# Rescheduling in the first projection and the delta output: where the gate-sum matmuls sit in the tile stream, and where ScalarE splits the next weight slab

A Trainium2 kernel in raw Bass, reviewed for correctness before it was run.

## The reference

~~~python
import jax, jax.numpy as jnp
from jax import lax
import numpy as np
import math
D_MODEL = 1024
BATCH = 1
SEQ = 512
DEPTH = 1
SB_HEADS = 8
SB_HEAD_DIM = 64
SB_WIDTH = SB_HEADS * SB_HEAD_DIM
SB_BLOCK = 128
GDN_HEADS = 4
GDN_HEAD_DIM = 128
GDN_WIDTH = GDN_HEADS * GDN_HEAD_DIM
GDN_CHUNK = 64
CONV_K = 4
EPS = 1e-6
SPLIT_SIZES = (3 * SB_WIDTH, SB_WIDTH, 3 * GDN_WIDTH, GDN_WIDTH, GDN_HEADS, GDN_HEADS, D_MODEL, D_MODEL)
N_IN = 3 * SB_WIDTH + SB_WIDTH + 3 * GDN_WIDTH + GDN_WIDTH + 2 * GDN_HEADS + 2 * D_MODEL
def rms_norm(x, w):
    xf = x.astype(jnp.float32)
    y = xf * lax.rsqrt(jnp.mean(xf * xf, axis=-1, keepdims=True) + EPS)
    return (y * w.astype(jnp.float32)).astype(x.dtype)
def l2_normalize(x):
    return x * lax.rsqrt(jnp.sum(x * x, axis=-1, keepdims=True) + EPS)
def split_heads(t, n_heads, head_dim):
    b, s, _ = t.shape
    return t.reshape(b, s, n_heads, head_dim).transpose(0, 2, 1, 3)
def merge_heads(t):
    b, h, s, d = t.shape
    return t.transpose(0, 2, 1, 3).reshape(b, s, h * d)
def stick_breaking_attention(q, k, v):
    seq = q.shape[2]
    scale = SB_HEAD_DIM ** -0.5
    outs = []
    for blk in range(seq // SB_BLOCK):
        t0 = blk * SB_BLOCK
        t1 = t0 + SB_BLOCK
        qb = q[:, :, t0:t1].astype(jnp.float32)
        kb = k[:, :, :t1].astype(jnp.float32)
        vb = v[:, :, :t1].astype(jnp.float32)
        z = jnp.einsum('bhqd,bhkd->bhqk', qb, kb) * scale
        q_pos = t0 + jnp.arange(SB_BLOCK)[:, None]
        k_pos = jnp.arange(t1)[None, :]
        causal = k_pos < q_pos
        log_keep = jnp.where(causal, -jax.nn.softplus(z), 0.0)
        suffix = lax.cumsum(log_keep, axis=3, reverse=True) - log_keep
        log_a = jax.nn.log_sigmoid(z) + suffix
        a = jnp.where(causal, jnp.exp(log_a), 0.0)
        outs.append(jnp.einsum('bhqk,bhkd->bhqd', a, vb))
    return jnp.concatenate(outs, axis=2).astype(q.dtype)
def causal_depthwise_conv(x, w):
    channels = x.shape[-1]
    return lax.conv_general_dilated(
        x, w[:, None, :].astype(x.dtype), window_strides=(1,), padding=[(CONV_K - 1, 0)],
        dimension_numbers=('NWC', 'WIO', 'NWC'), feature_group_count=channels)
def gated_delta_rule_chunked(q, k, v, g, beta):
    b, h, seq, dk = q.shape
    dv = v.shape[-1]
    c = GDN_CHUNK
    n = seq // c
    q = q * dk ** -0.5
    q = q.reshape(b, h, n, c, dk)
    k = k.reshape(b, h, n, c, dk)
    v = v.reshape(b, h, n, c, dv)
    beta = beta.reshape(b, h, n, c)
    g = jnp.cumsum(g.reshape(b, h, n, c), axis=-1)
    idx = jnp.arange(c)
    lower_incl = idx[:, None] >= idx[None, :]
    strict = idx[:, None] > idx[None, :]
    decay = jnp.exp(jnp.where(lower_incl, g[..., :, None] - g[..., None, :], -jnp.inf))
    kk = jnp.einsum('bhnid,bhnjd->bhnij', k, k)
    m = jnp.where(strict, beta[..., :, None] * kk * decay, 0.0)
    rhs = jnp.concatenate([v * beta[..., None], k * (beta * jnp.exp(g))[..., None]], axis=-1)
    sol = lax.linalg.triangular_solve(m, rhs, left_side=True, lower=True, unit_diagonal=True)
    u = sol[..., :dv]
    w = sol[..., dv:]
    intra = jnp.where(lower_incl, jnp.einsum('bhnid,bhnjd->bhnij', q, k) * decay, 0.0)
    def step(state, inp):
        q_c, k_c, u_c, w_c, g_c, intra_c = inp
        v_new = u_c - jnp.einsum('bhcd,bhde->bhce', w_c, state)
        o = (jnp.einsum('bhcd,bhde->bhce', q_c * jnp.exp(g_c)[..., None], state)
             + jnp.einsum('bhij,bhje->bhie', intra_c, v_new))
        g_last = g_c[..., -1:]
        state = (state * jnp.exp(g_last)[..., None]
                 + jnp.einsum('bhcd,bhce->bhde', k_c * jnp.exp(g_last - g_c)[..., None], v_new))
        return state, o
    chunk_first = lambda t: jnp.moveaxis(t, 2, 0)
    xs = tuple(chunk_first(t) for t in (q, k, u, w, g, intra))
    state0 = jnp.zeros((b, h, dk, dv), jnp.float32)
    _, o = lax.scan(step, state0, xs)
    return jnp.moveaxis(o, 0, 2).reshape(b, h, seq, dv)
def hybrid_layer(x, pre_w, post_w, w_in, conv_w, a_log, dt_bias, gdn_norm_w,
                 w_branch_sb, w_branch_gdn, w_out):
    f32 = jnp.float32
    h = rms_norm(x, pre_w)
    proj = h @ w_in
    points = [int(p) for p in np.cumsum(SPLIT_SIZES)[:-1]]
    sb_qkv, sb_gate, gdn_qkv, gdn_gate, gdn_a, gdn_b, merge_sb, merge_gdn = jnp.split(proj, points, axis=-1)
    q_sb, k_sb, v_sb = [split_heads(t, SB_HEADS, SB_HEAD_DIM) for t in jnp.split(sb_qkv, 3, axis=-1)]
    o_sb = merge_heads(stick_breaking_attention(q_sb, k_sb, v_sb)) * jax.nn.silu(sb_gate)
    gdn_qkv = jax.nn.silu(causal_depthwise_conv(gdn_qkv, conv_w))
    q_g, k_g, v_g = [split_heads(t, GDN_HEADS, GDN_HEAD_DIM).astype(f32) for t in jnp.split(gdn_qkv, 3, axis=-1)]
    q_g = l2_normalize(q_g)
    k_g = l2_normalize(k_g)
    g = (-jnp.exp(a_log.astype(f32)) * jax.nn.softplus(gdn_a.astype(f32) + dt_bias.astype(f32))).transpose(0, 2, 1)
    beta = jax.nn.sigmoid(gdn_b.astype(f32)).transpose(0, 2, 1)
    o_g = gated_delta_rule_chunked(q_g, k_g, v_g, g, beta)
    o_g = merge_heads(rms_norm(o_g, gdn_norm_w)).astype(x.dtype) * jax.nn.silu(gdn_gate)
    merged = (jax.nn.sigmoid(merge_sb) * (o_sb @ w_branch_sb)
              + jax.nn.sigmoid(merge_gdn) * (o_g @ w_branch_gdn))
    y = merged @ w_out
    return x + rms_norm(y, post_w)
def first_inputs(seed: int = 0) -> dict:
    key = jax.random.key(seed)
    ks = jax.random.split(key, 12)
    f32 = jnp.float32
    def normal(k, shape, scale):
        return jax.random.normal(k, shape, f32) * scale
    x = normal(ks[0], (BATCH, SEQ, D_MODEL), 1.0)
    pre_norm_w = 1.0 + normal(ks[1], (DEPTH, D_MODEL), 0.05)
    post_norm_w = 1.0 + normal(ks[2], (DEPTH, D_MODEL), 0.05)
    w_in = normal(ks[3], (DEPTH, D_MODEL, N_IN), D_MODEL ** -0.5)
    conv_w = normal(ks[4], (DEPTH, CONV_K, 3 * GDN_WIDTH), CONV_K ** -0.5)
    a_log = jnp.log(jax.random.uniform(ks[5], (DEPTH, GDN_HEADS), f32, minval=0.5, maxval=16.0))
    dt = jnp.exp(jax.random.uniform(ks[6], (DEPTH, GDN_HEADS), f32,
                                    minval=math_log(0.001), maxval=math_log(0.1)))
    dt_bias = dt + jnp.log(-jnp.expm1(-dt))
    gdn_norm_w = 1.0 + normal(ks[7], (DEPTH, GDN_HEAD_DIM), 0.05)
    w_branch_sb = normal(ks[8], (DEPTH, SB_WIDTH, D_MODEL), SB_WIDTH ** -0.5)
    w_branch_gdn = normal(ks[9], (DEPTH, GDN_WIDTH, D_MODEL), GDN_WIDTH ** -0.5)
    w_out = normal(ks[10], (DEPTH, D_MODEL, D_MODEL), D_MODEL ** -0.5)
    return {"x": x, "pre_norm_w": pre_norm_w, "post_norm_w": post_norm_w, "w_in": w_in,
            "conv_w": conv_w, "a_log": a_log, "dt_bias": dt_bias, "gdn_norm_w": gdn_norm_w,
            "w_branch_sb": w_branch_sb, "w_branch_gdn": w_branch_gdn, "w_out": w_out}
def math_log(v):
    return float(np.log(v))
def first_block(x, pre_norm_w, post_norm_w, w_in, conv_w, a_log, dt_bias, gdn_norm_w,
              w_branch_sb, w_branch_gdn, w_out):
    for layer in range(DEPTH):
        x = hybrid_layer(x, pre_norm_w[layer], post_norm_w[layer], w_in[layer], conv_w[layer],
                         a_log[layer], dt_bias[layer], gdn_norm_w[layer],
                         w_branch_sb[layer], w_branch_gdn[layer], w_out[layer])
    return x
DIFF_HEADS = 4
DIFF_HEAD_DIM = 64
DIFF_WIDTH = DIFF_HEADS * 2 * DIFF_HEAD_DIM
FOX_HEADS = 8
FOX_HEAD_DIM = 64
FOX_WIDTH = FOX_HEADS * FOX_HEAD_DIM
MIX_WIDTH = DIFF_WIDTH + FOX_WIDTH
IN_COLS = 3 * DIFF_WIDTH + 3 * FOX_WIDTH + FOX_HEADS
D_FF = 4 * D_MODEL
N_BUCKETS = 32
MAX_DISTANCE = 128
Q_BLOCK = 128
NEG = -1e30
def rmsnorm(x, g):
    xf = x.astype(jnp.float32)
    y = xf * lax.rsqrt(jnp.mean(xf * xf, axis=-1, keepdims=True) + EPS)
    return (y * g.astype(jnp.float32)).astype(x.dtype)
def t5_bucket(dist):
    max_exact = N_BUCKETS // 2
    d = jnp.maximum(dist, 1).astype(jnp.float32)
    large = max_exact + (jnp.log(d / max_exact) / math.log(MAX_DISTANCE / max_exact)
                         * (N_BUCKETS - max_exact))
    large = jnp.minimum(large.astype(jnp.int32), N_BUCKETS - 1)
    return jnp.where(dist < max_exact, dist, large)
def token_mixer(h, w_in, b_f, lam_q1, lam_k1, lam_q2, lam_k2, subln_g, rel_bias, lambda_init):
    B, S, _ = h.shape
    proj = h @ w_in
    o = 0
    dq = proj[..., o:o + DIFF_WIDTH].reshape(B, S, 2 * DIFF_HEADS, DIFF_HEAD_DIM); o += DIFF_WIDTH
    dk = proj[..., o:o + DIFF_WIDTH].reshape(B, S, 2 * DIFF_HEADS, DIFF_HEAD_DIM); o += DIFF_WIDTH
    dv = proj[..., o:o + DIFF_WIDTH].reshape(B, S, DIFF_HEADS, 2 * DIFF_HEAD_DIM); o += DIFF_WIDTH
    fq = proj[..., o:o + FOX_WIDTH].reshape(B, S, FOX_HEADS, FOX_HEAD_DIM); o += FOX_WIDTH
    fk = proj[..., o:o + FOX_WIDTH].reshape(B, S, FOX_HEADS, FOX_HEAD_DIM); o += FOX_WIDTH
    fv = proj[..., o:o + FOX_WIDTH].reshape(B, S, FOX_HEADS, FOX_HEAD_DIM); o += FOX_WIDTH
    f_logit = proj[..., o:o + FOX_HEADS].astype(jnp.float32) + b_f.astype(jnp.float32)
    cum = jnp.cumsum(jax.nn.log_sigmoid(f_logit), axis=1)
    cum_k = jnp.transpose(cum, (0, 2, 1))
    lam = (jnp.exp(jnp.sum(lam_q1.astype(jnp.float32) * lam_k1.astype(jnp.float32)))
           - jnp.exp(jnp.sum(lam_q2.astype(jnp.float32) * lam_k2.astype(jnp.float32)))
           + lambda_init)
    dist_bias = rel_bias[t5_bucket(jnp.arange(S))]
    kpos = jnp.arange(S)
    nb = S // Q_BLOCK
    def to_blocks(a):
        return jnp.swapaxes(a.reshape(B, nb, Q_BLOCK, *a.shape[2:]), 0, 1)
    def block(args):
        i, qd, qf, cq = args
        qpos = i * Q_BLOCK + jnp.arange(Q_BLOCK)
        rel = qpos[:, None] - kpos[None, :]
        causal = rel >= 0
        sd = jnp.einsum('bqhd,bkhd->bhqk', qd, dk).astype(jnp.float32) * (DIFF_HEAD_DIM ** -0.5)
        bias = jnp.transpose(dist_bias[jnp.maximum(rel, 0)], (2, 0, 1)).astype(jnp.float32)
        sd = sd.reshape(B, DIFF_HEADS, 2, Q_BLOCK, S) + bias[:, None]
        pd = jax.nn.softmax(jnp.where(causal, sd, NEG), axis=-1)
        ad = pd[:, :, 0] - lam * pd[:, :, 1]
        od = jnp.einsum('bhqk,bkhe->bqhe', ad.astype(dv.dtype), dv)
        od = rmsnorm(od, subln_g) * (1.0 - lambda_init)
        sf = jnp.einsum('bqhd,bkhd->bhqk', qf, fk).astype(jnp.float32) * (FOX_HEAD_DIM ** -0.5)
        sf = sf + jnp.transpose(cq, (0, 2, 1))[..., :, None] - cum_k[..., None, :]
        pf = jax.nn.softmax(jnp.where(causal, sf, NEG), axis=-1)
        of = jnp.einsum('bhqk,bkhd->bqhd', pf.astype(fv.dtype), fv)
        return jnp.concatenate([od.reshape(B, Q_BLOCK, DIFF_WIDTH),
                                of.reshape(B, Q_BLOCK, FOX_WIDTH)], axis=-1)
    out = lax.map(block, (jnp.arange(nb), to_blocks(dq), to_blocks(fq), to_blocks(cum)))
    return jnp.swapaxes(out, 0, 1).reshape(B, S, MIX_WIDTH)
def second_inputs(seed: int = 0) -> dict:
    key = jax.random.key(seed)
    ks = jax.random.split(key, 20)
    f32 = jnp.float32
    nrm = lambda k, shape, s: jax.random.normal(k, shape, f32) * s
    return {
        "x": jax.random.normal(ks[0], (BATCH, SEQ, D_MODEL), f32),
        "ln_attn_pre": 1.0 + nrm(ks[1], (DEPTH, D_MODEL), 0.05),
        "w_in": nrm(ks[2], (DEPTH, D_MODEL, IN_COLS), D_MODEL ** -0.5),
        "b_f": 2.0 + nrm(ks[3], (DEPTH, FOX_HEADS), 0.1),
        "lam_q1": nrm(ks[4], (DEPTH, DIFF_HEAD_DIM), 0.1),
        "lam_k1": nrm(ks[5], (DEPTH, DIFF_HEAD_DIM), 0.1),
        "lam_q2": nrm(ks[6], (DEPTH, DIFF_HEAD_DIM), 0.1),
        "lam_k2": nrm(ks[7], (DEPTH, DIFF_HEAD_DIM), 0.1),
        "subln_g": 1.0 + nrm(ks[8], (DEPTH, 2 * DIFF_HEAD_DIM), 0.05),
        "rel_bias": nrm(ks[9], (N_BUCKETS, DIFF_HEADS), 0.5),
        "w_out": nrm(ks[10], (DEPTH, MIX_WIDTH, D_MODEL), MIX_WIDTH ** -0.5),
        "ln_attn_post": 1.0 + nrm(ks[11], (DEPTH, D_MODEL), 0.05),
        "ln_mlp_pre": 1.0 + nrm(ks[12], (DEPTH, D_MODEL), 0.05),
        "w_up": nrm(ks[13], (DEPTH, D_MODEL, D_FF), D_MODEL ** -0.5),
        "w_down": nrm(ks[14], (DEPTH, D_FF, D_MODEL), D_FF ** -0.5),
        "ln_mlp_post": 1.0 + nrm(ks[15], (DEPTH, D_MODEL), 0.05),
    }
def second_block(x, ln_attn_pre, w_in, b_f, lam_q1, lam_k1, lam_q2, lam_k2, subln_g, rel_bias,
              w_out, ln_attn_post, ln_mlp_pre, w_up, w_down, ln_mlp_post):
    for l in range(DEPTH):
        lambda_init = 0.8 - 0.6 * math.exp(-0.3 * l)
        h = rmsnorm(x, ln_attn_pre[l])
        mix = token_mixer(h, w_in[l], b_f[l], lam_q1[l], lam_k1[l], lam_q2[l], lam_k2[l],
                          subln_g[l], rel_bias, lambda_init)
        x = x + rmsnorm(mix @ w_out[l], ln_attn_post[l])
        h = rmsnorm(x, ln_mlp_pre[l])
        u = jnp.square(jax.nn.relu(h @ w_up[l]))
        x = x + rmsnorm(u @ w_down[l], ln_mlp_post[l])
    return x
def setup_inputs(seed=0):
    out = dict(first_inputs(seed))
    for name, value in second_inputs(seed + 1).items():
        if name != "x":
            out[name + "_2"] = value
    return out
def reference(
    x, pre_norm_w, post_norm_w, w_in, conv_w, a_log, dt_bias, gdn_norm_w, w_branch_sb,
    w_branch_gdn, w_out, ln_attn_pre_2, w_in_2, b_f_2, lam_q1_2, lam_k1_2, lam_q2_2, lam_k2_2,
    subln_g_2, rel_bias_2, w_out_2, ln_attn_post_2, ln_mlp_pre_2, w_up_2, w_down_2,
    ln_mlp_post_2,
):
    x = first_block(
        x, pre_norm_w, post_norm_w, w_in, conv_w, a_log, dt_bias, gdn_norm_w, w_branch_sb,
        w_branch_gdn, w_out,
    )
    return second_block(
        x, ln_attn_pre_2, w_in_2, b_f_2, lam_q1_2, lam_k1_2, lam_q2_2, lam_k2_2, subln_g_2,
        rel_bias_2, w_out_2, ln_attn_post_2, ln_mlp_pre_2, w_up_2, w_down_2, ln_mlp_post_2,
    )
_drawn_inputs = setup_inputs
def setup_inputs(seed=0):
    import zlib
    import numpy as np
    out = dict(_drawn_inputs(seed))
    spreads = {}
    factors = {'b_f_2': 39.216, 'lam_q1_2': 26.158, 'lam_k1_2': 2.782, 'lam_q2_2': 8.0, 'lam_k2_2': 8.0}
    for name, (base, spread) in spreads.items():
        noise = np.random.default_rng([zlib.crc32(name.encode()), seed]).standard_normal(out[name].shape)
        drawn = base * np.exp(spread * noise) if base else spread * noise
        out[name] = __import__('jax').numpy.asarray(drawn.astype(out[name].dtype))
    for name, factor in factors.items():
        out[name] = (out[name] * factor).astype(out[name].dtype)
    return out
~~~

## The kernel before

This version passed the check below.

Parts that the change does not touch are left out, as marked.

~~~python
import numpy as np
import concourse.bass as bass
from concourse import mybir
F32 = mybir.dt.float32
F32R = mybir.dt.float32r
BF16 = mybir.dt.bfloat16
ALU = mybir.AluOpType
ACT = mybir.ActivationFunctionType
AXX = mybir.AxisListType.X
P = 128
T, D = 512, 1024
NT, KT = T // P, D // P
KB = 1024
EPS = 1e-6
NEG = -1e30
LAM_INIT = 0.8 - 0.6 * float(np.exp(-0.3 * 0))
MATS = ["ident", "upper", "after", "ones", "causal", "ahead", "eye32", "block32"]
BLOCK = 16
LEVELS = (4, 5, 6)
HALF = T // 2
NORM_BANKS = (((4, 5, 6, 7), (4, 5, 6, 7)), ((4, 5, 0, 1), (6, 7, 2, 3)), ((4, 5, 0, 1), (6, 7, 2, 3)))
FIRST_BANKS = ((2, 3, 0, 1), (4, 5, 0, 1), (4, 5, 0, 1))
def tile_bank(r, tile):
    return FIRST_BANKS[r][tile] if tile < 4 else tile % 2
SLABS_A = 0
SLABS_MERGE = 32
SLABS_BRANCH = 48
SLABS_OUT = 56
SLABS_B = 64
SLABS_OUT2 = 88
SLABS_UP = 96
SLABS_DOWN = 128
SLABS_END = 160
A_COLS = [2048, 2560, 3072, 0, 512, 1024, 1536, 3584]
B_COLS = [0, 512, 1024, 1536, 2048, 2560]
MERGE0 = 4104
OUT2_K = (0, 4, 2, 6)
PARTS = ((0, 0), (0, 1), (1, 0))
# ... lines 39 to 44 left out
FARTHEST = int(bucket(np.array([255]))[0])
def shape_constants():
    p, f = np.arange(P)[:, None], np.arange(P)[None, :]
    mats = {
        "ident": p == f, "upper": p <= f, "after": p > f, "ones": np.ones((P, P)), "causal": np.where(f > p, NEG, 0.0),
# ... lines 50 to 58 left out
def bias_constants():
    m = np.arange(384)
    hot = (bucket(np.maximum(255 - m, 0))[None, :] == np.arange(32)[:, None]).astype(np.float32)
    return hot
class Memory:
    def __init__(self, nc):
# ... lines 65 to 112 left out
        self.banks = [nc.alloc_psum_tensor(f"bank{b}", [P, T], F32).ap() for b in range(8)]
# ... lines 114 to 126 left out
        self.bias_rows = nc.dram_tensor("bias_rows", (4, 384), F32, kind="Internal").ap()
        self.cums = nc.dram_tensor("cums", (8, T), F32, kind="Internal").ap()
        self.skew = nc.dram_tensor("skew", (4, P * 384 + 128), F32, kind="Internal").ap()
# ... lines 130 to 233 left out
def sync_program(nc, t, out, m, s):
# ... lines 235 to 255 left out
    for n in range(32):
# ... lines 257 to 263 left out
        if n == 16:
            sp.wait_ge(s.skew_out, 16)
            for h in range(4):
                sp.dma_start(m.skew[h, 0:P * 384].rearrange("(p m) -> p m", p=P), m.bias_rows[h].partition_broadcast(P)).then_inc(s.skew_out, 16)
        tall(SLABS_A + n, w1, w1, A_COLS[c] + i * P, 4)
        if n == 3:
            sp.dma_start(m.wab.rearrange("p (k n) -> p k n", k=8),
# ... lines 271 to 303 left out
        if i > 1:
            sp.wait_ge(s.f_dve[0], 16 * (i - 2) + 13)
            sp.wait_ge(s.f_dve[1], 16 * (i - 2) + 13)
        sp.dma_start(m.cum[:, 2 * (i % 2):2 * (i % 2) + 2, :], m.cums[2 * i:2 * i + 2, :].partition_broadcast(P)).then_inc(s.f_c[i % 2], 16)
    for n in range(24):
        i, c = divmod(n, 6)
        tall(SLABS_B + n, w2, w2, B_COLS[c] + i * P, 4)
        if n == 10:
            sp.wait_ge(s.small_dve, 29)
            sp.dma_start(m.cums, m.cumT).then_inc(s.cum_out, 16)
        if n == 11:
            sums_for(0)
            sums_for(1)
        if n == 20:
            sums_for(2)
    for n in range(8):
        half, kk = divmod(n, 4)
        wide(SLABS_OUT2 + n, t["w_out_2"], 2 * kk if half else OUT2_K[kk], half * 512)
        if n == 2:
            sums_for(3)
    for n in range(32):
        tall(SLABS_UP + n, t["w_up_2"], t["w_up_2"], n * P, 4)
    for n in range(32):
        half, kk = divmod(n, 16)
        wide(SLABS_DOWN + n, t["w_down_2"], 2 * kk, half * 512)
    for j in range(NT):
        for half in range(2):
            f = slice(512 * half, 512 * half + 512)
            sp.wait_ge(s.row_added, 2 * (8 + j) + half + 1)
            sp.dma_start(out[0, j * P:(j + 1) * P, f], m.x1[:, j, f]).then_inc(s.out, 16)
    sp.wait_ge(s.out, 16 * 2 * NT)
def tensor_program(nc, m, s):
    pe = nc.tensor
    banks, mat = m.banks, m.mat
    ident = mat["ident"]
    class Tall:
        def __init__(self, slab, tiles, bank_free, done=0):
            self.slab, self.tiles, self.bank_free, self.at = slab, tiles, bank_free, 24 * done
        def to(self, end):
            while self.at < end:
                tile, term = divmod(self.at, 24)
                k, part = divmod(term, 3)
                n, bank = self.slab + tile, banks[tile % 2]
                if term == 0:
                    pe.wait_ge(s.slab_lo[n % 4], n // 4 + 1)
                    self.bank_free(tile)
                a, b = PARTS[part]
                p = pe.matmul(bank, m.slab_k8(n % 4)[:, a, k, :], m.hT[:, b, k, :], start=term == 0, stop=term == 23)
                if term == 23:
                    p.then_inc(s.slab_done[n % 4], 1)
                self.at += 1
        def rest(self):
            self.to(24 * self.tiles)
    def norm_transposes(scr, r, half):
        pe.wait_ge(s.n_scaled, 4 * r + 2 * half + 2)
        if half:
            pe.wait_ge(s.hT_lo, 16 * r + 8)
        for k in range(KT):
            o = banks[NORM_BANKS[r][half][k // 2]][:, HALF * (k % 2):HALF * (k % 2) + HALF]
            for j in range(2):
                p = pe.transpose(chunk(o, j), scr[:, 2 * half + j, k * P:(k + 1) * P], ident)
            if k % 2:
                p.then_inc(s.n_T, 1)
    def half_tiles(r, slab, half, tiles=(0, 1, 2, 3)):
        f = slice(HALF * half, HALF * half + HALF)
        for tile in tiles:
            n, bank = slab + tile, banks[tile_bank(r, tile)]
            if half == 0:
                pe.wait_ge(s.slab_lo[n % 4], n // 4 + 1)
            for k in range(KT):
                if tile == 0:
                    pe.wait_ge(s.hT_lo, 16 * r + 8 * half + max(k + 1, 2))
                for part, (a, b) in enumerate(PARTS):
                    p = pe.matmul(bank[:, f], m.slab_k8(n % 4)[:, a, k, :], m.hT[:, b, k, f], start=k == 0 and part == 0, stop=k == 7 and part == 2)
            if half == 1:
                p.then_inc(s.slab_done[n % 4], 1)
    def narrow(w, acc):
        for k in range(KT):
            for b in range(2):
                p = pe.matmul(acc[0:64, :], w[:, k, :], m.hT[:, b, k, :], start=k == 0 and b == 0, stop=k == KT - 1 and b == 1)
        return p
    def narrow_rows(sums, acc):
        for j in range(NT):
            p = pe.matmul(acc[:, j * 8:(j + 1) * 8], sums[:, j * P:(j + 1) * P], mat["eye32"][0:64, 0:8], start=True, stop=True)
        return p
    pe.wait_ge(s.w_zero, 2)
    zeros = m.wab_s.rearrange("p k n -> p (k n)")
    for _ in range(14):
        pe.matmul(banks[3], zeros[:, 0:P], zeros, start=True, stop=True)
    pe.wait_ge(s.rows_in, 16 * 6)
    pe.transpose(banks[2][:, 0:73], m.stage[0:73, :], ident[0:73, 0:73]).then_inc(s.cols_T, 1)
    pe.wait_ge(s.cols, 1)
    norm_transposes(m.scr, 0, 0)
    half_tiles(0, SLABS_A, 0, (0, 1))
    norm_transposes(m.scr, 0, 1)
    half_tiles(0, SLABS_A, 0, (2, 3))
    half_tiles(0, SLABS_A, 1)
    def tile_a_free(first):
        def wait(tile):
            if (first + tile) // 2:
                pe.wait_ge(s.tile_a[tile % 2], (first + tile) // 2)
        return wait
    tiles = Tall(SLABS_A, 8, tile_a_free(0), 4)
    pe.wait_ge(s.small_dve, 1)
    narrow(m.wab_s, banks[5]).then_inc(s.small_pe, 1)
    pe.wait_ge(s.small_in, 16 * 10)
    pe.matmul(banks[4][0:4, 0:384], m.rel, m.hot, start=True, stop=True).then_inc(s.cols_T, 1)
    tiles.to(112)
    pe.wait_ge(s.small_dve, 9)
    narrow_rows(m.ab_sums, banks[6]).then_inc(s.small_pe, 1)
    tiles.to(133)
    pe.wait_ge(s.small_dve, 17)
    gb = banks[7].rearrange("p (a n) -> p a n", a=8)
    for n, name in enumerate(("upper", "after", "ones")):
        p = pe.matmul(gb[:, n, 0:16].rearrange("p (h c) -> p h c", h=4), mat[name], m.gates[:, :, 0, :], start=True, stop=True)
    p.then_inc(s.small_pe, 1)
    tiles.rest()
    qT, kT, bv, bk, kd, qg, intra, MT, Ca, Cb, X, XT, PP, misc, tmp, gate = m.gbuf
    S = misc[:, 0:P]
    Cs, CX = (Ca, Cb), (tmp, PP)
    def delta_decay(i):
        if i:
            pe.wait_ge(s.o_dve, 4 * (i - 1) + 1)
        else:
            pe.wait_ge(s.small_act, 10)
        pe.wait_ge(s.decay_in, 2 * i + 1)
        pe.matmul(banks[7], mat["ones"], Ca, start=True, stop=True).then_inc(s.delta_ps, 1)
    def delta_k_rows(i):
        pe.wait_ge(s.k_dve, 2 * i + 2)
        if i:
            pe.wait_ge(s.state, 7 * i - 1)
        else:
            pe.wait_ge(s.small_dve, 12)
        for c in range(4):
            p = pe.transpose(chunk(banks[6], c), chunk(kT, c), ident)
        p.then_inc(s.delta_ps, 1)
    def delta_v_rows(i):
        pe.wait_ge(s.v_dve, 2 * i + 2)
        pe.wait_ge(s.decay_exp, 3 * i + 1)
        for c in range(4):
            p = pe.transpose(chunk(banks[7], c), chunk(PP, c), ident)
        p.then_inc(s.delta_ps, 1)
    def delta_gram(i):
        if i:
            pe.wait_ge(s.o_act, 4 * (i - 1) + 2)
        else:
            pe.wait_ge(s.small_act, 7)
        for c in range(4):
            p = pe.matmul(chunk(banks[5], c), chunk(kT, c), chunk(kT, c), start=True, stop=True)
        p.then_inc(s.delta_ps, 1)
        pe.wait_ge(s.q_dve, 2 * i + 2)
        pe.wait_ge(s.bk_kd, 2 * (i + 1))
        for c in range(4):
            p = pe.matmul(chunk(banks[6], c), chunk(kT, c), chunk(qT, c), start=True, stop=True)
        p.then_inc(s.delta_ps, 1)
    def delta_gram_T(i):
        pe.wait_ge(s.gram_set, 2 * i + 1)
        for c in range(4):
            p = pe.transpose(chunk(banks[5], c), chunk(X, c), ident)
        p.then_inc(s.delta_ps, 1)
    def delta_level_first(i, l):
        C, w = Cs[l % 2], 1 << l
        pe.wait_ge(s.lev_c, 3 * i + l - 3)
        pe.wait_ge(s.inv, 7 * i + 2 * (l - 3))
        for c in range(4):
            o = banks[5][:, c * 64:(c + 1) * 64].rearrange("p (b w) -> p b w", w=w)
            p = pe.matmul(o, chunk(C, c), by_level(chunk(X, c), l)[:, :, 0, :], start=True, stop=True)
        p.then_inc(s.lev_ps, 1)
    def delta_level_second(i, l):
        Y, w = CX[l % 2], 1 << l
        pe.wait_ge(s.lev_y, 3 * i + l - 3)
        pe.wait_ge(s.lev_zero, 3 * i + l - 3)
        if l == LEVELS[0]:
            pe.wait_ge(s.k_gate, 3 * i + 3)
            pe.wait_ge(s.gram_set, 2 * i + 2)
        for c in range(4):
            o = banks[6][:, c * 64:(c + 1) * 64].rearrange("p (b w) -> p b w", w=w)
            p = pe.matmul(o, chunk(Y, c), by_level(chunk(XT, c), l)[:, :, 1, :], start=True, stop=True)
        if l < LEVELS[-1]:
            for c in range(4):
                o = banks[7][:, c * 64:(c + 1) * 64].rearrange("p (b w) -> p b w", w=w)
                p = pe.matmul(o, chunk(XT, c), by_level(chunk(Y, c), l)[:, :, 0, :], start=True, stop=True)
        p.then_inc(s.lev_ps, 1)
    def delta_solve(i):
        pe.wait_ge(s.inv, 7 * (i + 1))
        for c in range(4):
            p = pe.matmul(chunk(banks[5], c), chunk(XT, c), chunk(bv, c), start=True, stop=True)
        p.then_inc(s.state_ps, 1)
        for c in range(4):
            p = pe.matmul(chunk(banks[7], c), chunk(bk, c), chunk(XT, c), start=True, stop=True)
        p.then_inc(s.state_ps, 1)
    def delta_from_state(i, c):
        pe.wait_ge(s.state, 7 * i + 2 * c)
        pe.wait_ge(s.w_set, i + 1)
        pe.matmul(banks[5][:, 0:P], chunk(Cb, c), S, start=True, stop=True).then_inc(s.state_ps, 1)
        pe.wait_ge(s.qg, i + 1)
        pe.matmul(chunk(banks[7], c), S, chunk(qg, c), start=True, stop=False)
    def delta_chunk(i, c):
        pe.wait_ge(s.state, 7 * i + 2 * c + 1)
        pe.wait_ge(s.w_set, i + 1)
        p = pe.matmul(chunk(banks[7], c), chunk(Ca, c), chunk(intra, c), start=c == 0, stop=True)
        if c < 3:
            pe.matmul(banks[6][:, 0:P], chunk(kd, c), chunk(Ca, c), start=True, stop=True).then_inc(s.state_ps, 1)
        else:
            p.then_inc(s.state_ps, 1)
    def delta_o_sum(i):
        pe.wait_ge(s.o_dve, 4 * i + 2)
        pe.matmul(banks[5], mat["ones"], tmp, start=True, stop=True).then_inc(s.o_sum, 1)
    qc, kc, vn, La, Lb, pa, pb, Csa, Csb, sgate = m.sbuf
    def stick_v_rows(i):
        if i:
            pe.wait_ge(s.osb_dve, 2 * i)
        else:
            pe.wait_ge(s.cols, 2)
        pe.wait_ge(s.tile_a[1], 4 * i + 3)
        for c in range(4):
            p = pe.transpose(chunk(banks[4], c), m.rawsb[:, 2, c * P:(c + 1) * P], ident)
        p.then_inc(s.sb_T, 1)
    def stick_z(i, t_):
        w = (t_ + 1) * P
        for h in range(2):
# ... lines 525 to 548 left out
    for i in range(3):
        tiles = Tall(SLABS_A + 8 * (i + 1), 8, tile_a_free(8 * (i + 1)))
        tiles.to(4)
        delta_k_rows(i)
# ... lines 553 to 689 left out
    for c in range(8):
# ... lines 691 to 701 left out
        p.then_inc(s.slab_done[n % 4], 1)
    def half_slab(n, src, kk, half_banks, rows, first, last, order=(0, 1, 2, 3), ready=lambda j: None):
        w = m.slab_k2(n % 4)
        for kl in rows:
            for j in order:
                ready(j)
                for part, (b, a) in enumerate(PARTS):
                    p = pe.matmul(banks[half_banks[j]], src[:, a, kk + kl, j * P:(j + 1) * P], w[:, b, kl, :],
                                  start=first and kl == 0 and part == 0, stop=last and kl == 1 and part == 2)
                    yield p
    def half_by_tokens(slab, src, half_banks, scr, r):
        for pair in range(2):
            for q in range(4):
                n = slab + q
                w = m.slab_k2(n % 4)
                if pair == 0:
# ... lines 718 to 727 left out
                if pair == 1:
                    p.then_inc(s.slab_done[n % 4], 1)
    def next_halves(slab, scr, r):
        half_tiles(r, slab, 0)
        norm_transposes(scr, r, 1)
        half_tiles(r, slab, 1)
    for q in range(4):
        n = SLABS_OUT + q
# ... lines 736 to 766 left out
    DIFF_T = ((3, 0), (2, 1))
# ... lines 768 to 1029 left out
def scalar_program(nc, t, m, s):
# ... lines 1031 to 1067 left out
    first_squares(1)
    split(SLABS_A)
    act.wait_ge(s.cols_T, 1)
    act.copy(m.colp[:, 0:73], banks[2][:, 0:73]).then_inc(s.cols, 1)
    act.wait_ge(s.cols, 1)
    act.wait_ge(s.memsets, 5)
    norm_high(0, 0, m.prew_col, (0, 1, 2, 3))
    split(SLABS_A + 1)
    norm_high(0, 0, m.prew_col, (4, 5, 6, 7))
    first_squares(2)
    first_squares(3)
    split(SLABS_A + 2)
    act.wait_ge(s.n_rstd, 8)
    act.activation(m.scr[:, 3, :], m.x1[:, 3, :], ACT.Copy, scale=m.stat[:, 3:4]).then_inc(s.n_scaled, 1)
    split(SLABS_A + 3)
    norm_high(0, 1, m.prew_col)
    def tile_a(g, early=False):
        n, b = g % 8, g % 2
        slab = SLABS_A + g
        if g > 1 and not early:
            split(slab + 2)
        act.wait_ge(s.slab_done[slab % 4], slab // 4 + 1)
        if g >= 8:
            i = g // 8
            if n < 3:
                act.wait_ge(s.conv, 12 * (i - 1) + 4 * (n + 1))
            elif n < 5:
                act.wait_ge(s.sb_qk, 2 * (i - 1) + n - 2)
            elif n == 5:
                act.wait_ge(s.sb_T, i)
            elif n == 6:
                act.wait_ge(s.sbg_dve, 2 * i)
            else:
                act.wait_ge(s.g_dve, 2 * i)
        dst = m.raw_tiles[n][:, ::-1] if n in (4, 5) else m.raw_tiles[n]
        act.copy(dst, banks[tile_bank(0, g)]).then_inc(s.tile_a[b], 1)
    qT, kT, bv, bk, kd, qg, intra, MT, Ca, Cb, X, XT, PP, misc, tmp, gate = m.gbuf
    CX = (tmp, PP)
    def q_tile(i):
        return MT if i else tmp
    def v_tile(i):
        return bv if i else X
    def delta_q_log(i):
        if i:
            act.wait_ge(s.lev_c, 3 * i)
        act.wait_ge(s.conv, 12 * i + 4)
        log_of_sigmoid(q_tile(i), qT, s.q_sig, 4 * i)
    def delta_k_log(i):
        if i:
            act.wait_ge(s.state_ps, 9 * i - 7)
        act.wait_ge(s.conv, 12 * i + 8)
        log_of_sigmoid(XT, kT, s.k_sig, 4 * i)
    def delta_v_log(i):
        act.wait_ge(s.conv, 12 * i + 12)
        log_of_sigmoid(v_tile(i), PP, s.v_sig, 4 * i)
    def delta_q_square(i):
        if i:
            act.wait_ge(s.o_dve, 4 * (i - 1) + 2)
        act.wait_ge(s.q_dve, 2 * i + 2)
        act.activation(m.q_sq, qT, ACT.Square, scale=P * EPS ** 0.5).then_inc(s.q_sq, 1)
    def delta_k_norm(i):
        ks = m.k_stat
        act.wait_ge(s.delta_ps, 6 * i + 1)
        for c in range(4):
            p = act.activation(chunk(XT, c), chunk(banks[6], c), ACT.Square, accum_out=ks[:, 0, c:c + 1])
        p.then_inc(s.k_norm, 1)
        act.wait_ge(s.k_norm, 4 * i + 1)
        act.activation(ks[:, 0, :], ks[:, 0, :], ACT.Ln, bias=m.eps_c).then_inc(s.k_norm, 1)
        act.wait_ge(s.k_norm, 4 * i + 2)
        act.activation(ks[:, 1, :], ks[:, 0, :], ACT.Exp, scale=-0.5).then_inc(s.k_norm, 1)
        act.activation(ks[:, 2, :], ks[:, 0, :], ACT.Exp, scale=-1.0).then_inc(s.k_norm, 1)
    tile_a(0)
    act.wait_ge(s.wab_in, 16)
    act.wait_ge(s.w_zero, 2)
    act.copy(m.wab_s[:, :, 0:8], m.wab.rearrange("p (k n) -> p k n", k=8)).then_inc(s.small_act, 1)
    tile_a(2)
    tile_a(1)
    delta_q_log(0)
    delta_k_log(0)
    delta_v_log(0)
    act.wait_ge(s.small_dve, 8)
    act.activation(m.stat[:, 62:64], m.stat[:, 60:62], ACT.Exp).then_inc(s.small_act, 1)
    tile_a(3)
    act.wait_ge(s.small_dve, 13)
    act.activation(m.sp_e, m.sp_z, ACT.Abs).then_inc(s.small_act, 1)
    exponential(tmp, s.q_dve, 1, s.q_sig)
    act.wait_ge(s.small_act, 3)
    act.activation(m.sp_e, m.sp_e, ACT.Exp, scale=-1.0).then_inc(s.small_act, 1)
    act.wait_ge(s.small_act, 4)
    act.activation(m.sp_e, m.sp_e, ACT.Ln, bias=m.one_c).then_inc(s.small_act, 1)
    act.activation(m.ea, m.alog, ACT.Exp).then_inc(s.small_act, 1)
    exponential(XT, s.k_dve, 1, s.k_sig)
    act.activation(m.be, m.ab[:, :, 4:8], ACT.Exp, scale=-1.0).then_inc(s.small_act, 1)
    exponential(X, s.v_dve, 1, s.v_sig)
    split(SLABS_A + 6)
    split(SLABS_A + 7)
    act.wait_ge(s.small_pe, 3)
    gb = banks[7].rearrange("p (a n) -> p a n", a=8)
    act.copy(m.gcum, gb[:, 0, 0:16].rearrange("p (h c) -> p h c", h=4))
    for n in range(3):
        act.activation(m.gates[:, :, 2 + n, :], gb[:, n, 0:16].rearrange("p (h c) -> p h c", h=4), ACT.Exp).then_inc(s.small_act, 1)
    def delta_decay(i):
        act.wait_ge(s.decay_diff, 2 * i + 2)
        act.activation(misc, banks[7], ACT.Exp).then_inc(s.decay_exp, 1)
        act.activation(Cb, Cb, ACT.Exp, scale=-1.0).then_inc(s.decay_exp, 1)
        act.activation(Ca, Ca, ACT.Exp).then_inc(s.decay_exp, 1)
    def delta_mT(i):
        act.wait_ge(s.delta_ps, 6 * (i + 1))
        act.copy(MT, banks[5]).then_inc(s.mT_set, 1)
    def delta_level(i, l):
        w = 1 << l
        act.wait_ge(s.lev_ps, 6 * i + 2 * (l - 3) - 1)
        act.copy(by_level(CX[l % 2], l)[:, :, 0, :], banks[5][:, 0:T // 2].rearrange("p (cb w) -> p cb w", w=w)).then_inc(s.lev_y, 1)
    def delta_w(i):
        act.wait_ge(s.state_ps, 9 * i + 2)
        act.copy(Cb, banks[7]).then_inc(s.w_set, 1)
    def delta_out(i):
        act.wait_ge(s.o_dve, 4 * i + 1)
        act.activation(tmp, X, ACT.Square).then_inc(s.o_act, 1)
        act.wait_ge(s.o_sum, i + 1)
        act.activation(tmp, banks[5], ACT.Ln, bias=m.eps_q, scale=1.0 / P).then_inc(s.o_act, 1)
        act.wait_ge(s.o_act, 4 * i + 2)
        act.activation(tmp, tmp, ACT.Exp, scale=-0.5).then_inc(s.o_act, 1)
    def delta_out_high(i):
        act.wait_ge(s.o_dve, 4 * i + 4)
        act.copy(m.ogd[:, 0, i, :], X).then_inc(s.o_act, 1)
    qc, kc, vn, La, Lb, pa, pb, Csa, Csb, sgate = m.sbuf
    def stick_v(i):
        act.wait_ge(s.sb_T, i + 1)
        act.copy(vn, banks[4]).then_inc(s.sb_v, 1)
    def stick_soft(i, t_):
        w = (t_ + 1) * P
        for h in range(2):
            act.wait_ge(s.sb_z[h], 4 * i + t_ + 1)
            log_of_sigmoid((pa, pb)[h][:, 0:w], banks[2 + h][:, 0:w], s.sb_act[h], 16 * i + 4 * t_)
    def stick_exp(i, t_):
        w = (t_ + 1) * P
        for h in range(2):
            act.wait_ge(s.sb_x[h], 4 * i + t_ + 1)
            act.activation((pa, pb)[h][:, 0:w], (La, Lb)[h][:, 0:w], ACT.Exp).then_inc(s.sb_act[h], 1)
    def stick_weights(i, t_):
        w = (t_ + 1) * P
        for h in range(2):
            act.wait_ge(s.sb_wT[h], 4 * i + t_ + 1)
            act.copy((Csa, Csb)[h][:, 0:w], banks[2 + h][:, 0:w]).then_inc(s.sb_w[h], 1)
    def stick_gate(i):
        log_of_sigmoid(sgate, m.rawsb[:, 3, :], s.sbg_sig, 4 * i)
        exponential(sgate, s.sbg_dve, 2 * i + 1, s.sbg_sig)
    def stick_out(i):
        act.wait_ge(s.osb_dve, 2 * i + 1)
        act.copy(m.osb[:, 0, i, :], La).then_inc(s.osb_hi, 1)
    for g in range(4, 8):
        tile_a(g, early=g < 6)
    for i in range(3):
        g = 8 * (i + 1)
        delta_k_norm(i)
        stick_soft(i, 0)
        tile_a(g)
        stick_exp(i, 0)
        stick_v(i)
        stick_weights(i, 0)
        delta_decay(i)
        delta_q_square(i)
        stick_soft(i, 1)
        stick_exp(i, 1)
        delta_mT(i)
        tile_a(g + 1)
        stick_weights(i, 1)
        tile_a(g + 2)
        log_of_sigmoid(gate, m.rawg, s.g_sig, 4 * i)
        stick_soft(i, 2)
        exponential(gate, s.g_dve, 2 * i + 1, s.g_sig)
        delta_level(i, 4)
        tile_a(g + 3)
        stick_exp(i, 2)
        stick_gate(i)
        delta_level(i, 5)
        stick_weights(i, 2)
        stick_soft(i, 3)
        delta_level(i, 6)
        delta_q_log(i + 1)
        tile_a(g + 4)
        stick_exp(i, 3)
        exponential(MT, s.q_dve, 2 * i + 3, s.q_sig)
        delta_w(i)
        delta_k_log(i + 1)
        delta_v_log(i + 1)
        stick_weights(i, 3)
        tile_a(g + 5)
        exponential(XT, s.k_dve, 2 * i + 3, s.k_sig)
        exponential(bv, s.v_dve, 2 * i + 3, s.v_sig)
        stick_out(i)
        split(SLABS_A + g + 8)
        delta_out(i)
        tile_a(g + 6, early=True)
        delta_out_high(i)
        tile_a(g + 7)
    def merge_tile(n):
        slab = SLABS_MERGE + n
        split(slab + 2)
        if n:
            exponential(merge_dst(n - 1), s.mg_min, n, s.mg_sig)
        act.wait_ge(s.slab_done[slab % 4], slab // 4 + 1)
        if n == 4:
            act.wait_ge(s.steps, 120)
        if n == 8:
            act.wait_ge(s.conv, 48)
            act.wait_ge(s.sb_qk, 8)
            act.wait_ge(s.sb_T, 4)
            act.wait_ge(s.sbg_dve, 8)
            act.wait_ge(s.g_dve, 8)
        log_of_sigmoid(merge_dst(n), banks[n % 2], s.mg_sig, 4 * n)
    def merge_dst(n):
        return m.sig_sb[:, n, :] if n < 8 else m.sig_gd[:, n - 8, :]
    i = 3
    delta_k_norm(i)
    merge_tile(0)
    delta_decay(i)
    delta_q_square(i)
    log_of_sigmoid(gate, m.rawg, s.g_sig, 4 * i)
    merge_tile(1)
    merge_tile(2)
    delta_mT(i)
    merge_tile(3)
    stick_soft(i, 0)
    exponential(gate, s.g_dve, 2 * i + 1, s.g_sig)
    stick_v(i)
    stick_exp(i, 0)
    merge_tile(4)
    stick_weights(i, 0)
    delta_level(i, 4)
    stick_soft(i, 1)
    stick_gate(i)
    stick_exp(i, 1)
    delta_level(i, 5)
    stick_weights(i, 1)
    merge_tile(5)
    stick_soft(i, 2)
    delta_level(i, 6)
    merge_tile(6)
    stick_exp(i, 2)
    delta_w(i)
    stick_weights(i, 2)
    stick_soft(i, 3)
    merge_tile(7)
    stick_exp(i, 3)
    merge_tile(8)
    delta_out(i)
    stick_weights(i, 3)
    delta_out_high(i)
    stick_out(i)
    for n in range(9, 16):
        merge_tile(n)
    exponential(merge_dst(15), s.mg_min, 16, s.mg_sig)
    for c in range(8):
        split(SLABS_BRANCH + c + 2)
        act.wait_ge(s.branch, 4 * c + 3)
        act.copy(m.merged[:, 0, c, :], m.mtmp[:, c % 2, 0, :]).then_inc(s.br_hi, 1)
    def row_squares(r, j, half, bank, scr):
        f = slice(512 * half, 512 * half + 512)
        act.activation(scr[:, j, f], banks[bank], ACT.Square, accum_out=m.stat[:, 8 + 3 * j + half:9 + 3 * j + half]).then_inc(s.r_sq[half], 1)
    def norm_scale(r, j, scr):
        act.wait_ge(s.n_rstd, 2 * (4 * r + j + 1))
        act.activation(scr[:, j, :], m.x1[:, j, :], ACT.Copy, scale=m.stat[:, 4 + j:5 + j]).then_inc(s.n_scaled, 1)
    def residual(r, slab, lo_banks, hi_banks, scr, split_next, weight):
        act.wait_ge(s.slab_done[(slab - 1) % 4], (slab - 1) // 4 + 1)
        for j in range(NT):
            row_squares(r, j, 0, lo_banks[j], scr)
        for j in range(2):
            act.wait_ge(s.half_done, 3 * r + j + 1)
            row_squares(r, j, 1, hi_banks[j], scr)
        act.wait_ge(s.row_added, 8 * r + 2)
        norm_squares(r + 1, 0, m.x1, scr, 4)
        split(split_next)
        act.wait_ge(s.row_added, 8 * r + 4)
        norm_squares(r + 1, 1, m.x1, scr, 4)
        norm_scale(r + 1, 0, scr)
        norm_scale(r + 1, 1, scr)
        split(split_next + 1)
        norm_high(r + 1, 0, weight)
        split(split_next + 2)
        act.wait_ge(s.half_done, 3 * r + 3)
        row_squares(r, 2, 1, hi_banks[2], scr)
        act.wait_ge(s.slab_done[(slab + 3) % 4], (slab + 3) // 4 + 1)
        row_squares(r, 3, 1, hi_banks[3], scr)
        split(split_next + 3)
        for j in range(2, NT):
            act.wait_ge(s.row_added, 8 * r + 2 * j + 2)
            norm_squares(r + 1, j, m.x1, scr, 4)
        norm_high(r + 1, 1, weight)
    for n in range(SLABS_OUT + 2, SLABS_OUT + 8):
        split(n)
    act.wait_ge(s.post_in, 16)
    residual(0, SLABS_OUT + 4, (4, 5, 6, 7), (0, 1, 2, 3), m.scr2, SLABS_B, m.aprew_col)
    def tile_b(g):
        n, b, i = g % 6, g % 2, g // 6
        slab = SLABS_B + g
        if g > 1:
            split(slab + 2)
        act.wait_ge(s.slab_done[slab % 4], slab // 4 + 1)
        if i:
            if n in (0, 1):
                act.wait_ge(s.d_qk, 4 * (i - 1) + 2 * n + 2)
            elif n == 2:
# ... lines 1372 to 1394 left out
    DIFF_T = ((3, 0), (2, 1))
# ... lines 1396 to 1574 left out
def vector_program(nc, t, m, s):
# ... lines 1576 to 1579 left out
    def norm_scale(r, j, src, scr, col):
        dve.wait_ge(s.n_rstd, 2 * (4 * r + j + 1))
        dve.tensor_scalar(scr[:, j, :], src[:, j, :], stat[:, col + j:col + j + 1], None, ALU.mult).then_inc(s.n_scaled, 1)
    def norm_low(r, half, weight):
        f = slice(HALF * half, HALF * half + HALF)
# ... lines 1585 to 1603 left out
    S = misc[:, 0:P]
    CX = (tmp, PP)
    def delta_conv(i, n, dst):
# ... lines 1607 to 1611 left out
        dve.wait_ge(s.tile_a[n % 2], 4 * i + n // 2 + 1)
        dve.tensor_scalar(dst, m.cin[:, n, 0:T], m.conv_col[:, n, 0, i:i + 1], None, ALU.mult).then_inc(s.conv, 1)
        for j in range(1, 4):
            dve.wait_ge(s.conv, at + j)
# ... lines 1616 to 1636 left out
    dve.wait_ge(s.small_dve, 6)
    dve.tensor_scalar(m.late, mat["after"], NEG, None, ALU.mult)
    dve.tensor_reduce(stat[:, 60:61], lq1, AXX, ALU.add).then_inc(s.small_dve, 1)
    dve.tensor_reduce(stat[:, 61:62], lq2, AXX, ALU.add).then_inc(s.small_dve, 1)
# ... lines 1641 to 1648 left out
    dve.wait_ge(s.small_dve, 10)
    dve.tensor_scalar(m.lam_c, m.lam_c, LAM_INIT, None, ALU.add).then_inc(s.small_dve, 1)
    dve.wait_ge(s.small_pe, 2)
    dve.tensor_copy(m.ab, banks[6][:, 0:32].rearrange("p (c n) -> p c n", c=4)).then_inc(s.small_dve, 1)
# ... lines 1653 to 1660 left out
    dve.scalar_tensor_tensor(m.sp_z, m.sp_z, 0.0, m.sp_e, ALU.max, ALU.add).then_inc(s.small_dve, 1)
    dve.tensor_scalar(m.be, m.be, 1.0, None, ALU.add).then_inc(s.small_dve, 1)
    dve.wait_ge(s.small_dve, 15)
    dve.scalar_tensor_tensor(m.gates[:, :, 0, :].rearrange("p h c -> p c h"), m.sp_z, -1.0,
# ... lines 1665 to 1746 left out
    def delta_state(i, c):
# ... lines 1748 to 1754 left out
        dve.tensor_tensor(chunk(Ca, c + 1), chunk(Ca, c + 1), banks[5][:, 0:P], ALU.subtract).then_inc(s.state, 1)
    def delta_out(i):
        dve.wait_ge(s.state_ps, 9 * i + 9)
        dve.tensor_copy(X, banks[7]).then_inc(s.o_dve, 1)
# ... lines 1759 to 1769 left out
    def stick_qk(i):
# ... lines 1771 to 1773 left out
        dve.wait_ge(s.tile_a[0], 4 * i + 3)
        dve.tensor_scalar(qc, m.rawsb[:, 0, :], 64 ** -0.5, None, ALU.mult).then_inc(s.sb_qk, 1)
        dve.tensor_copy(kc, m.rawsb[:, 1, :]).then_inc(s.sb_qk, 1)
    def stick_soft(i, t_):
        w = (t_ + 1) * P
        at = 4 * i + t_
        for h in range(2):
            dve.wait_ge(s.sb_act[h], 4 * at + 1)
            dve.tensor_scalar((La, Lb)[h][:, 0:w], banks[2 + h][:, 0:w], 0.0, None, ALU.max).then_inc(s.sb_l[h], 1)
        for h in range(2):
            if at:
# ... lines 1785 to 1802 left out
    for i in range(3):
# ... lines 1804 to 1836 left out
        stick_out(i)
        delta_out(i)
        times(kT, kT, XT, s.k_sig, 4 * i + 8, s.k_dve)
        if i < 2:
# ... lines 1841 to 1881 left out
    delta_state(i, 2)
    delta_out(i)
    merge_least(8)
    stick_out(i)
# ... lines 1886 to 1940 left out
    dve.tensor_tensor(m.wf_s[:, :, 32:40], m.wf.rearrange("p (k n) -> p k n", k=8), m.wf_s[:, :, 0:8].bitcast(F32), ALU.subtract).then_inc(s.small_dve, 1)
    dve.tensor_scalar(m.sg_bc, m.sg_bc, 1.0 - LAM_INIT, None, ALU.mult).then_inc(s.small_dve, 1)
    dve.wait_ge(s.small_pe, 4)
    dve.tensor_copy(m.f_sums, banks[2][0:64, :]).then_inc(s.small_dve, 1)
# ... lines 1945 to 1949 left out
    dve.wait_ge(s.small_pe, 6)
    dve.tensor_scalar(m.cumT, banks[7][0:8, :], -1.0, None, ALU.mult).then_inc(s.small_dve, 1)
    qd, kd2, qf, kf = m.qk_b
    vd, od, *diff_rows = m.bbuf[:6]
    vf, fox_rows = m.fox_v, m.bbuf[6:]
    DIFF_T = ((3, 0), (2, 1))
# ... lines 1956 to 1959 left out
    def diff_max(i, n, r, part, bank):
# ... lines 1961 to 1970 left out
        dve.wait_ge(s.d_max[n], at + 1)
        dve.tensor_scalar(mx, mx, -1.0, None, ALU.mult).then_inc(s.d_max[n], 1)
    def diff_weights(i, n, r):
        w = (DIFF_T[n][r] + 1) * P
# ... lines 1975 to 1983 left out
        dve.scalar_tensor_tensor(st[:, 5:6], st[:, 5:6], -1.0, m.lam_c, ALU.mult, ALU.mult).then_inc(sem, 1)
        dve.tensor_scalar(a, a, st[:, 4:5], None, ALU.mult).then_inc(sem, 1)
        dve.wait_ge(sem, at + 4)
        dve.scalar_tensor_tensor(a, b, st[:, 5:6], a, ALU.mult, ALU.add).then_inc(sem, 1)
# ... lines 1988 to 1997 left out
    def fox_max(i, h, t_):
# ... lines 1999 to 2006 left out
        dve.wait_ge(s.f_dve[h], at + 1)
        dve.tensor_scalar(mx, mx, -1.0, None, ALU.mult).then_inc(s.f_dve[h], 1)
    def fox_recip(i, h, t_):
        st = stat[:, 16 + 4 * h:20 + 4 * h]
        dve.wait_ge(s.f_act[h], 8 * i + 2 * t_ + 1)
        dve.reciprocal(st[:, 2:3], st[:, 1:2]).then_inc(s.f_dve[h], 1)
    def fox_normed(i, h, t_):
        st, sc = stat[:, 16 + 4 * h:20 + 4 * h], fox_rows[h][:, 0:(t_ + 1) * P]
        dve.wait_ge(s.f_dve[h], 16 * i + 4 * t_ + 3)
        dve.tensor_scalar(sc, sc, st[:, 2:3], None, ALU.mult).then_inc(s.f_dve[h], 1)
    def fox_mix(i):
        dve.wait_ge(s.f_mhi, i + 1)
# ... lines 2019 to 2130 left out
def gpsimd_program(nc, m, s):
# ... lines 2132 to 2147 left out
    def diff_rstd(i):
        pool.wait_ge(s.d_act[0], 8 * (i + 1))
        rstd(stat[:, 24:28], P, s.d_act[1], 8 * (i + 1), s.d_rstd, i)
    def residual(r, slab):
        row_rstd(r, 0)
        row_rstd(r, 1)
        norm_rstd(r + 1, 0, 4)
        norm_rstd(r + 1, 1, 4)
        split(slab)
        split(slab + 1)
        split(slab + 2)
        row_rstd(r, 2)
        row_rstd(r, 3)
        split(slab + 3)
        norm_rstd(r + 1, 2, 4)
        norm_rstd(r + 1, 3, 4)
# ... lines 2164 to 2192 left out
    for i in range(3):
        n = SLABS_A + 8 * (i + 1) + 2
        split(n)
        delta_masks(i)
# ... lines 2197 to 2250 left out
_INS = ["x", "pre_norm_w", "post_norm_w", "w_in", "conv_w", "a_log", "dt_bias", "gdn_norm_w", "w_branch_sb",
# ... lines 2252 to 2254 left out
def declared(nc, shapes, per):
    t = {n: nc.dram_tensor(f"in_{n}", s, F32, kind="ExternalInput").ap() for n, s in shapes.items()}
    out = nc.dram_tensor("out_0", shapes["x"], F32, kind="ExternalOutput").ap()
# ... lines 2258 to 2271 left out
~~~

## The change

The change fills idle time in two places. On TensorE, more of the first projection's tile stream is issued before the small gate-sum matmuls, so the engine has work while VectorE prepares `m.gates`. On ScalarE, the next weight slab is split inside `delta_out`, between the square and the wait for the matmul that sums it. The sum's round trip then hides behind the split.

~~~diff
--- before.py
+++ after.py
@@ -410,9 +410,9 @@
     pe.matmul(banks[4][0:4, 0:384], m.rel, m.hot, start=True, stop=True).then_inc(s.cols_T, 1)
     tiles.to(112)
     pe.wait_ge(s.small_dve, 9)
     narrow_rows(m.ab_sums, banks[6]).then_inc(s.small_pe, 1)
-    tiles.to(133)
+    tiles.to(145)
     pe.wait_ge(s.small_dve, 17)
     gb = banks[7].rearrange("p (a n) -> p a n", a=8)
     for n, name in enumerate(("upper", "after", "ones")):
         p = pe.matmul(gb[:, n, 0:16].rearrange("p (h c) -> p h c", h=4), mat[name], m.gates[:, :, 0, :], start=True, stop=True)
@@ -1180,11 +1180,13 @@
         act.copy(by_level(CX[l % 2], l)[:, :, 0, :], banks[5][:, 0:T // 2].rearrange("p (cb w) -> p cb w", w=w)).then_inc(s.lev_y, 1)
     def delta_w(i):
         act.wait_ge(s.state_ps, 9 * i + 2)
         act.copy(Cb, banks[7]).then_inc(s.w_set, 1)
-    def delta_out(i):
+    def delta_out(i, slab=None):
         act.wait_ge(s.o_dve, 4 * i + 1)
         act.activation(tmp, X, ACT.Square).then_inc(s.o_act, 1)
+        if slab is not None:
+            split(slab)
         act.wait_ge(s.o_sum, i + 1)
         act.activation(tmp, banks[5], ACT.Ln, bias=m.eps_q, scale=1.0 / P).then_inc(s.o_act, 1)
         act.wait_ge(s.o_act, 4 * i + 2)
         act.activation(tmp, tmp, ACT.Exp, scale=-0.5).then_inc(s.o_act, 1)
@@ -1256,10 +1258,9 @@
         tile_a(g + 5)
         exponential(XT, s.k_dve, 2 * i + 3, s.k_sig)
         exponential(bv, s.v_dve, 2 * i + 3, s.v_sig)
         stick_out(i)
-        split(SLABS_A + g + 8)
-        delta_out(i)
+        delta_out(i, SLABS_A + g + 8)
         tile_a(g + 6, early=True)
         delta_out_high(i)
         tile_a(g + 7)
     def merge_tile(n):
~~~

## The check

The check is the build for the chip, then a run in the instruction-level simulator with its race detector on. The run must end, and the outputs must be finite and agree with the reference within bounds. The ways it can end:

A. it passes
B. a data race: two accesses to the same memory (SBUF, PSUM or DRAM) that nothing orders, a PSUM bank conflict among them
C. a semaphore race: a wait that different increments can meet, or an increment or clear that is not ordered with a wait and can change what the wait sees
D. deadlock or hang: instructions wait on each other for ever, whether the build finds the cycle, the simulator stops, or the run times out
E. NaN or inf turns up in an output or on the way
F. wrong values: finite, but they differ from the reference by more than the check allows
G. a read of memory that was never written or still holds another tile's data, or an access out of bounds
H. the build refuses the kernel: no space, an operand or instruction that the hardware rules do not allow, or a check of the builder such as low-precision accumulation
I. the chip stops the program with an error

## The review, before the run

**TensorE: `tiles.to(145)` (highest risk).** The stream is `Tall(SLABS_A, 8, tile_a_free(0), 4)`, so `at` starts at 24·4 = 96. Each tile has 24 terms.
- Tile 4 covers 96..119, tile 5 covers 120..143, and tile 6 starts at 144.
- The old `to(133)` stopped inside tile 5.
- The new `to(145)` runs while `at < 145`, so it also issues `at = 144`. There `divmod(144, 24)` gives tile 6, term 0.

Term 0 is where a tile does its waits, so two new waits now precede the gate matmuls.

1. `pe.wait_ge(s.slab_lo[n % 4], n // 4 + 1)` with n = 6 needs `slab_lo[2] >= 2`. ScalarE calls `split(SLABS_A + 6)` before its wait for the gate sums. Slab 2 was finished by `half_tiles(0, SLABS_A, 1)`. The visible lines give no reason for this wait to block.

2. `self.bank_free(6)` runs `pe.wait_ge(s.tile_a[tile % 2], (first + tile) // 2)`, which is `tile_a[0] >= 3`. Tile 6 reuses bank 0, so tile 4 must have been copied out first. The increments come from ScalarE's `act.copy(dst, banks[tile_bank(0, g)]).then_inc(s.tile_a[b], 1)` with even g, so the third one is `tile_a(4)`.

**Where ScalarE issues `tile_a(4)`.** Its program order is `tile_a(0)`, `tile_a(2)`, `tile_a(1)`, `tile_a(3)`, the exponentials, `split(SLABS_A + 6)`, `split(SLABS_A + 7)`, then `act.wait_ge(s.small_pe, 3)`. After that wait come the copy to `m.gcum` and the three `m.gates` exponentials. Only then does `for g in range(4, 8): tile_a(g, early=g < 6)` run. At the `small_pe` wait, `tile_a[0]` is 2, from g = 0 and g = 2.

**Who raises `small_pe` to 3.** `narrow(m.wab_s, banks[5])` gives 1 and `narrow_rows(m.ab_sums, banks[6])` gives 2. The third comes from the `p.then_inc(s.small_pe, 1)` after the upper/after/ones matmuls. TensorE issues those after `tiles.to(145)`.

The cycle is therefore closed. TensorE waits for `tile_a[0] >= 3` before the gate matmuls, and ScalarE waits for `small_pe >= 3` before `tile_a(4)`. Both queues run in order, and no visible line increments either semaphore elsewhere. Timing cannot help. The old 133 was safe because tile 5 needs only `tile_a[1] >= 2` (tiles 1 and 3), which precedes the wait. 144 would also avoid this cycle; 145 crosses the tile boundary by one matmul.

**Gate bank.** The gate matmuls write bank 7 and the tile stream uses banks 0 and 1. An open group in bank 0 would not be disturbed by the gate matmuls.

**ScalarE: split inside `delta_out`.** The split moves from before the `o_dve` wait to after the Square and before `act.wait_ge(s.o_sum, i + 1)`.
- The slab is the same, `SLABS_A + g + 8`, and is split once per trip, so the order of splits is unchanged.
- TensorE's `delta_o_sum` waits on `o_dve >= 4 * i + 2`. The Square's `o_act` now fires before the split, which can only help that chain.
- The `o_act` counts do not change: Square, Ln, Exp, then the high copy give four per trip.
- `tmp` is held between Square and Ln as before. The Ln still waits for `o_sum`, so the matmul has read `tmp` before it is overwritten.
- The last call, `delta_out(i)` at i = 3, uses `slab=None` and is unchanged.

**Numerics, shapes, layouts.** No operand, dtype or access pattern changes. Accumulation order within each tile is the same.

The place that deserves the least trust is `tiles.to(145)` set against `act.wait_ge(s.small_pe, 3)`. The run should stop early in the first block, with TensorE, ScalarE and everything behind them waiting.

A 2%, B 1%, C 1%, D 94%, E 0.5%, F 0.5%, G 0.5%, H 0.3%, I 0.2%

Forecast: D.

## The result

The version deadlocked.

~~~text
DeadlockException: Deadlock detected!
simulate(): machine quiescent with 50 timeline(s) still parked — deadlock:
  core 0 I-1044: parked on DeviceAcquire { device: Engine { engine: PE, component: WAIT_STAGE }, role: OTHER, parts: DeviceParts { mask: 65535, mode: 0 } }
  core 0 I-1044: parked on SemWait { wait: SyncWait { sync_type: semaphore, id: 142, ant_name: Some("tile_a0"), wait_mode: sem_ge_imm, wait_value: Some(3), wait_reg: None }, receive_overhead_ns: 29 }
  core 0 I-1046: parked on DeviceAcquire { device: Engine { engine: PE, component: WAIT_STAGE }, role: OTHER, parts: DeviceParts { mask: 65535, mode: 0 } }
  core 0 I-1047: parked on DeviceAcquire { device: Engine { engine: PE, component: WAIT_STAGE }, role: OTHER, parts: DeviceParts { mask: 65535, mode: 0 } }
  core 0 I-1048: parked on DeviceAcquire { device: Engine { engine: PE, component: WAIT_STAGE }, role: OTHER, parts: DeviceParts { mask: 65535, mode: 0 } }
  core 0 I-1049: parked on DeviceAcquire { device: Engine { engine: PE, component: WAIT_STAGE }, role: OTHER, parts: DeviceParts { mask: 65535, mode: 0 } }
  core 0 I-1050: parked on DeviceAcquire { device: Engine { engine: PE, component: WAIT_STAGE }, role: OTHER, parts: DeviceParts { mask: 65535, mode: 0 } }
  core 0 I-1051: parked on DeviceAcquire { device: Engine { engine: PE, component: WAIT_STAGE }, role: OTHER, parts: DeviceParts { mask: 65535, mode: 0 } }
  core 0 I-1052: parked on DeviceAcquire { device: Engine { engine: PE, component: WAIT_STAGE }, role: OTHER, parts: DeviceParts { mask: 65535, mode: 0 } }
  core 0 I-1059: parked on DeviceAcquire { device: Engine { engine: PE, component: ISSUE_QUEUE }, role: OTHER, parts: DeviceParts { mask: 65535, mode: 0 } }
  core 0 I-11208: parked on SemWait { wait: SyncWait { sync_type: semaphore, id: 104, ant_name: Some("slab_hi0"), wait_mode: sem_ge_imm, wait_value: Some(3), wait_reg: None }, receive_overhe
~~~

## The repair

A later version passed the same check. Against the failing version:

~~~diff
--- before.py
+++ after.py
@@ -405,19 +405,19 @@
         return wait
     tiles = Tall(SLABS_A, 8, tile_a_free(0), 4)
     pe.wait_ge(s.small_dve, 1)
     narrow(m.wab_s, banks[5]).then_inc(s.small_pe, 1)
     pe.wait_ge(s.small_in, 16 * 10)
     pe.matmul(banks[4][0:4, 0:384], m.rel, m.hot, start=True, stop=True).then_inc(s.cols_T, 1)
     tiles.to(112)
     pe.wait_ge(s.small_dve, 9)
     narrow_rows(m.ab_sums, banks[6]).then_inc(s.small_pe, 1)
-    tiles.to(145)
+    tiles.to(142)
     pe.wait_ge(s.small_dve, 17)
     gb = banks[7].rearrange("p (a n) -> p a n", a=8)
     for n, name in enumerate(("upper", "after", "ones")):
         p = pe.matmul(gb[:, n, 0:16].rearrange("p (h c) -> p h c", h=4), mat[name], m.gates[:, :, 0, :], start=True, stop=True)
     p.then_inc(s.small_pe, 1)
     tiles.rest()
     qT, kT, bv, bk, kd, qg, intra, MT, Ca, Cb, X, XT, PP, misc, tmp, gate = m.gbuf
     S = misc[:, 0:P]
     Cs, CX = (Ca, Cb), (tmp, PP)
~~~

## Why

**The fault.** The line is `tiles.to(145)`. The stream starts at 24·4 = 96, and each tile has 24 terms, so tile 4 is 96..119, tile 5 is 120..143 and tile 6 begins at 144. `while self.at < end` with 145 therefore issues position 144, which is tile 6, term 0. With the old value 133 the loop ended at position 132, term 12 of tile 5.

Term 0 is not just one more matmul. The branch `if term == 0:` waits for the slab and then calls `self.bank_free(tile)`. For tile 6, with `first` = 0, that is `pe.wait_ge(s.tile_a[tile % 2], (first + tile) // 2)`, or `tile_a[0] >= 3`.

**Code order on TensorE.** In the failing version the order is:
1. `narrow` and `narrow_rows`, which bring `small_pe` to 2.
2. `tiles.to(145)`, which ends with the wait for `tile_a[0] >= 3` and the one matmul behind it.
3. The gate matmuls, whose `p.then_inc(s.small_pe, 1)` gives the third increment.

**Code order on ScalarE.**
1. `tile_a(0)`, `tile_a(2)`, `tile_a(1)` and later `tile_a(3)`. Tiles 0 and 2 bring `tile_a[0]` to 2.
2. `split(SLABS_A + 6)`, `split(SLABS_A + 7)`, then `act.wait_ge(s.small_pe, 3)`.
3. The copy to `m.gcum` and the three exponentials.
4. `for g in range(4, 8):`, where `tile_a(4)` would give the third `tile_a[0]`.

TensorE's waiter at step 2 needs ScalarE's step 4. ScalarE's waiter at step 2 needs TensorE's step 3. Each needed increment stands behind its own engine's blocked wait, so neither can move.

**The message.** It shows I-1044 in PE's `WAIT_STAGE`, parked on `tile_a0` with `wait_value: Some(3)`. This is the first TensorE wait for that value in the printed code. The slab wait ahead of it is not the one reported. The following PE instructions are parked behind it on the same stage and on `ISSUE_QUEUE`.

**The repair.** The only changed line is `tiles.to(142)`. It stops after position 141, term 21 of tile 5. Tile 5's own bank wait is `tile_a[1] >= 2`, met by tiles 1 and 3, both copied before ScalarE's `small_pe` wait. The gate matmuls then run and raise `small_pe` to 3, and ScalarE reaches `tile_a(4)`. Tile 6's wait now falls in `tiles.rest()`, after the increment that ScalarE needs. This removes the cycle itself; no wait was dropped or weakened.

The other part of the change, the `split(slab)` inside `delta_out`, is not touched by the repair. The repaired version keeps it and passes, and in ScalarE's order it comes after `tile_a(4)`, which is never reached, so it has no part in this cycle.

**Not settled.** By the arithmetic 143 and 144 would also avoid this cycle; no run of either is shown. The printed message covers only some of the 50 parked timelines and is cut off, so ScalarE's park on `small_pe` is read from the code. What I-11208 is, parked on `slab_hi0`, cannot be tied to a printed line. Nothing here shows whether the later position saves time.

## On a chip

Yes, a chip would hang as well, since the two waits form a cycle that no timing can break. The Trainium skill's page "TensorE: Matmul & The Clock Gate" says that matmuls stay in program order, with only weight loads pulled ahead, and that ScalarE is a strict FIFO; its page "Debugging Trainium Hangs" lists unsatisfiable semaphore waits as a cause of hangs. No chip run is shown.

## The review in hindsight

The review was right, and it named the exact wait that the tool later reported: "`tile_a[0] >= 3`".

The deciding step was to turn the bare number 145 into a tile and a term: "There `divmod(144, 24)` gives tile 6, term 0." That showed that the longer stretch does more than add matmuls, because term 0 carries two waits. The second step was to find the producer of the third `tile_a[0]`, which is `tile_a(4)`, and to place it in ScalarE's program order behind `act.wait_ge(s.small_pe, 3)`. With `small_pe` counted to 2 before the gate matmuls, the cycle was complete.

It also checked the old value against the same rule and found that 133 was safe and that 144 would avoid this cycle. That fits the repair's 142. It cleared the `delta_out` part, which the repaired version keeps and passes with. No real flaw shows in the argument.

## What to carry to other kernels

When a change moves the point where one stream of work is interrupted, convert the position to tile and term, and list the waits that the extra stretch crosses. A single step over a tile boundary can bring in that tile's bank and slab waits. For each such wait, find the increment that meets it in the other engine's program order, and check that it does not stand behind a wait for something this engine issues only later.
